# A change to a kernel

A Trainium2 kernel in raw Bass for eight cores. Each change is traced through the code before it is run; then its result is given, and at the end why.

## The inputs

From the reference program:

~~~python
D_MODEL = 1024
BATCH = 1
SEQ = 16384
DEPTH = 1
N_MEM = 256
D_MIX = D_MODEL
D_A = D_MIX // 2
D_B = D_MIX - D_A
CONV_A_W = 3
CONV_B_W = 31
D_IN_ALL = 3 * D_A + 2 * D_B
XA_HEADS = 4
XA_HEAD_DIM = D_MODEL // XA_HEADS
D_FF = int(math.ceil((8 * D_MODEL / 3) / 256) * 256)
RMS_EPS = 1e-6
LN_EPS = 1e-5
kernel_name = "hybrid_parallel_conv_groups_xattn_swiglu"
def setup_inputs(seed: int = 0) -> dict:
    key = jax.random.key(seed)
    ks = jax.random.split(key, 24)
    f32 = jnp.float32
    def w(k, shape, fan_in):
        return jax.random.normal(k, shape, f32) * (fan_in ** -0.5)
    def gain(k, n):
        return jnp.ones((n,), f32) + 0.05 * jax.random.normal(k, (n,), f32)
    return {
        "x": jax.random.normal(ks[0], (BATCH, SEQ, D_MODEL), f32),
        "mem": jax.random.normal(ks[1], (BATCH, N_MEM, D_MODEL), f32),
        "mix_pre_g": gain(ks[2], D_MODEL),
        "w_mix_in": w(ks[3], (D_MODEL, D_IN_ALL), D_MODEL),
        "conv_a_w": w(ks[4], (CONV_A_W, D_A), CONV_A_W),
        "conv_b_w": w(ks[5], (CONV_B_W, D_B), CONV_B_W),
        "conv_b_b": 0.02 * jax.random.normal(ks[6], (D_B,), f32),
        "ln_b_g": gain(ks[7], D_B),
        "ln_b_b": 0.02 * jax.random.normal(ks[8], (D_B,), f32),
        "w_mix_out": w(ks[9], (D_MIX, D_MODEL), D_MIX),
        "mix_post_g": gain(ks[10], D_MODEL),
        "xa_pre_g": gain(ks[11], D_MODEL),
        "mem_norm_g": gain(ks[12], D_MODEL),
        "w_q": w(ks[13], (D_MODEL, XA_HEADS * XA_HEAD_DIM), D_MODEL),
        "w_k": w(ks[14], (D_MODEL, XA_HEADS * XA_HEAD_DIM), D_MODEL),
        "w_v": w(ks[15], (D_MODEL, XA_HEADS * XA_HEAD_DIM), D_MODEL),
        "w_o": w(ks[16], (XA_HEADS * XA_HEAD_DIM, D_MODEL), XA_HEADS * XA_HEAD_DIM),
        "xa_post_g": gain(ks[17], D_MODEL),
        "ffn_pre_g": gain(ks[18], D_MODEL),
        "w_gate": w(ks[19], (D_MODEL, D_FF), D_MODEL),
        "w_up": w(ks[20], (D_MODEL, D_FF), D_MODEL),
        "w_down": w(ks[21], (D_FF, D_MODEL), D_FF),
        "ffn_post_g": gain(ks[22], D_MODEL),
    }
~~~

## The kernel

This version passes the check below. Parts that the changes do not touch are left out, as marked.

~~~python
from contextlib import ExitStack
import numpy as np
import concourse.bass as bass
import concourse.mybir as mybir
from concourse.bass_utils import run_bass_kernel_spmd
F32 = mybir.dt.float32
BF16 = mybir.dt.bfloat16
ALU = mybir.AluOpType
AF = mybir.ActivationFunctionType
AX = mybir.AxisListType
NCORES = 8
D = 1024
SEQ = 16384
TPC = SEQ // NCORES
NB = TPC // 128
FT = 512
NF = TPC // FT
HALO = 32
NMEM = 256
DFF = 2816
NJ = DFF // 128
# ... lines 22 to 43 left out
class Waits:
# ... lines 45 to 47 left out
    def wait_ge(self, sem, v):
        if self.passed.get(sem.name, 0) < v:
            self.e.wait_ge(sem, v)
            self.passed[sem.name] = v
def build_program():
    nc = bass.Bass("TRN2", target_bir_lowering=False)
    dr = lambda name, shape, kind="ExternalInput", dt=F32: nc.dram_tensor(name, shape, dt, kind=kind).ap()
    scr = lambda name, shape, dt: nc.dram_tensor(name, shape, dt).ap()
    x_d = dr("x", [NB, 128, D])
# ... lines 57 to 66 left out
    wout_d = dr("w_out", [128, 8, D])
# ... lines 68 to 71 left out
    wgu_d = dr("w_gu", [128, NJ, 2, 8, 128])
    wd_d = dr("w_dn", [128, NJ, D])
    out_d = dr("out", [NB, 128, D], kind="ExternalOutput")
    x2_d = scr("x2", [NB, 128, D], F32)
# ... lines 76 to 78 left out
    with ExitStack() as stack:
        def buf(name, shape, dt, off):
            nbytes = int(np.prod(shape[1:])) * (4 if dt == F32 else 2)
            assert SB_BASE + off + nbytes <= SB_END, (name, off)
            return nc.alloc_sbuf_tensor_at(name, list(shape), dt, offset=SB_BASE + off)
# ... lines 84 to 99 left out
        wqT = buf("wqT", [128, 8, D], BF16, 126976)
        wing = buf("wing", [128, 8, D], BF16, 143616)
        zc = buf("zc", [128, P, 512], BF16, 16640)
        wo = buf("wo", [128, 8, D], BF16, 143616)
        cvx = buf("cvx", [128, 4, (2 + P) * TW], BF16, 160000)
        ev = buf("ev", [128, 3, 512], F32, 178720)
        cat = buf("cat", [128, TPC], F32, 184864)
        hmT = buf("hmT", [128, 8, NMEM], BF16, 193824)
        ones = buf("ones", [128, 128], F32, 197920)
        zph = buf("zph", [128, NG, HT], BF16, 198432)
        mkb = buf("mkb", [128, GC], BF16, 198688)
        hh = buf("hh", [128, 8, HT, P], BF16, 198720)
        zh = buf("zh", [HALO, 512], BF16, 199232)
        KT = buf("KT", [128, 8, NMEM], BF16, 200704)
# ... lines 114 to 122 stand in the diff
        pb = buf("pb", [128, 2, D], BF16, 151552)
        G3 = buf("G3", [128, D], F32, 155648)
        G1 = buf("G1", [128, D], F32, 161792)
        xr = buf("xr", [128, 4, D], F32, 178176)
        tms = [buf("tm%d" % i, [128, D], F32, o) for i, o in enumerate((194560, 143360))]
        hs = buf("hs", [128, 2, D], BF16, 198656)
        junk = buf("junk", [128, D], BF16, 202752)
        hs2 = buf("hs2", [128, D], BF16, 204800)
        G2 = buf("G2", [128, D], F32, 206848)
        wgu = buf("wgu", [128, NJ, 2, 8, 128], BF16, 0)
        wd = buf("wd", [128, NJ, D], BF16, 90112)
        actb = buf("actb", [128, NJ, FT], BF16, 143360)
        sg = buf("sg", [128, 2, FT], F32, 165888)
        sgb = buf("sgb", [128, D], BF16, 165888)
        h3 = [buf("h3a", [128, 8, FT], BF16, 169984), buf("h3b", [128, 8, FT], BF16, 135168)]
# ... lines 138 to 142 left out
        st = buf("st", [128, NST, 4], F32, o + 256)
        mx = buf("mx", [128, 4, 12], F32, o + 512)
        ident = buf("ident_s", [128, 128], BF16, o + 704)
        slot = [xr[:, i, :] for i in range(4)] + [xs[:, i, :] for i in range(4)]
        hst = [hs[:, 0, :], hs[:, 1, :], hs2[:, :]]
        pp = [stack.enter_context(nc.psum_tensor("pp%d" % i, [128, 1024], F32)) for i in range(4)]
        def tbv(h):
            return pp[0][:, h * 512:(h + 1) * 512].bitcast(BF16)
        def hcols(kc, s0, s1, t0, t1):
            return hT[:, kc, :].rearrange("p (s t) -> p s t", t=TW)[:, s0:s1, t0:t1]
        def sem(name):
            return stack.enter_context(nc.semaphore(name))
        l_xT = [[sem("l_xT%d_%d" % (i, k)) for k in range(5)] for i in range(3)]
        l_wc = [sem("l_wc%d" % c) for c in range(4)]
# ... lines 157 to 166 stand in the diff
            "p_r", "p_cv", "p_glu", "p_h", "p_kv", "p_b", "p_zt", "p_conv", "p_nt"))
        p_A, p_B, p_out, p_ta, p_sc, p_tp, p_t3, p_gu = (sem(n) for n in (
            "p_A", "p_B", "p_out", "p_ta", "p_sc", "p_tp", "p_t3", "p_gu"))
        a_sq, a_lg, a_r, a_cv, a_glu, a_kv, a_cat, a_zt, a_yb, a_am, a_bm = (sem(n) for n in (
            "a_sq", "a_lg", "a_r", "a_cv", "a_glu", "a_kv", "a_cat", "a_zt", "a_yb", "a_am", "a_bm"))
        a_sqp, a_sqa, a_sq3, a_exp, a_ta, a_t3, a_sg = (sem(n) for n in (
            "a_sqp", "a_sqa", "a_sq3", "a_exp", "a_ta", "a_t3", "a_sg"))
        o_ac, o_cv, o_e, o_r, o_le, o_ln = (sem(n) for n in ("o_ac", "o_cv", "o_e", "o_r", "o_le", "o_ln"))
        d_c, d_ac, d_h, d_cv, d_z, d_wc, d_cat, d_ya = (sem(n) for n in (
            "d_c", "d_ac", "d_h", "d_cv", "d_z", "d_wc", "d_cat", "d_ya"))
        d_conv, d_st, d_ag, d_nb, d_ln, d_am, d_bm, a_ln = (sem(n) for n in (
            "d_conv", "d_st", "d_ag", "d_nb", "d_ln", "d_am", "d_bm", "a_ln"))
        d_t, d_x, d_ha, d_max, d_rec, d_p, d_pT, d_h3, d_a = (sem(n) for n in (
            "d_t", "d_x", "d_ha", "d_max", "d_rec", "d_p", "d_pT", "d_h3", "d_a"))
# ... lines 181 to 183 left out
        CVO = [(0, 0), (0, 1), (0, 2), (1, 0), (1, 1), (1, 2), (0, 3), (1, 3)]
        CVO += [(q, c) for q in range(2, NQ) for c in range(4)]
        CI = order(CVO)
        RAFTER = {(0, 2): 1, (0, 3): 2, (2, 1): 3, (3, 1): 4, (4, 1): 5}
        GS = [("g", 0), ("g", 1), ("g", 2), ("hz",), ("g", 3), ("g", 4), ("kv", 0), ("g", 5), ("g", 6), ("b", 0),
              ("g", 7), ("g", 8), ("hzp",), ("g", 9), ("g", 10), ("b", 1), ("g", 11), ("g", 12), ("g", 13), ("b", 2),
              ("g", 14), ("kv", 1), ("g", 15), ("b", 3)]
        GI = order([n for n in GS if n[0] in ("g", "hz")])
        EV = [("c",) + u for u in CVO] + [n for n in GS if n[0] in ("g", "hz")]
        EVI = order(EV)
        def ev_slot(n):
            return EVI[n] % 3
        def ev_used(n):
            return (d_z, GI[n]) if n in GI else (d_cv, CI[n[1:]])
# ... lines 198 to 204 stand in the diff
            if 0 <= s - 3 < NB:
                OUTO.append(NB + s - 3)
            if 0 <= s - 4 < NB:
                RS.append(("p", NB + s - 4))
            if s < NB:
                RS.append(("p", s))
            if 0 <= s - 4 < 4:
                RS.append(("f", s - 4))
            if s < NB:
                RS.append(("a", s))
            if 0 <= s - 4 < NB:
                DXO.append(NB + s - 4)
            if s < NB:
                DXO.append(s)
            if 0 <= s - 2 < NB:
                TO.append(("a", s - 2))
            if 0 <= s - 5 < 4:
                TO.append(("f", s - 5))
            if s in NSTEP:
                TO += [("n", NSTEP[s], 0), ("n", NSTEP[s], 1)]
            if 0 <= s - 3 < NB:
                TO.append(("p", s - 3))
        OUTO += list(range(2 * NB, 3 * NB))
        DXO += list(range(2 * NB, 3 * NB))
        for t in range(NF):
# ... lines 230 to 236 stand in the diff
        for n in GS:
            if n[0] == "kv":
                PO += [("kv", n[1], 0), ("kv", n[1], 1)]
            elif n[0] == "b":
# ... lines 241 to 249 stand in the diff
                PO.append(("gu", 0, 3))
            if 0 <= s - 3 < NB:
                PO.append(("p", NB + s - 3))
        for t in range(NF):
            PO += [("gu", t, j) for j in range(4 if t == 0 else 0, NJ)] + [("p", 2 * NB + 4 * t + b) for b in range(4)]
        PAIR = {n: 1 + i % 3 for i, n in enumerate(PO)}
        assert len(PAIR) == len(PO)
        HSO = []
        for s in range(NB):
            if 0 <= s - 4 < 4:
                HSO.append(("f", s - 4))
            HSO.append(("a", s))
        HS = {n: i % 3 for i, n in enumerate(HSO)}
        HS.update({("f", B): B % 2 for B in range(4, NB)})
        last, HS_BEFORE = {}, {}
# ... lines 265 to 271 stand in the diff
        def placed(n, s):
            nload[s] += 1
            XL[n] = (s, nload[s])
        for b in range(NB):
            placed(("r", b), b % 8)
        for t in range(NF):
            if t + 1 < NF:
                for b in range(4):
                    placed(("f", 4 * t + 4 + b), b)
            for b in range(4):
                placed(("o", 4 * t + b), b)
        for kind, frm in (("x2", "r"), ("out", "o")):
            for b in range(NB):
                s = XL[(frm, b)][0]
                nstore[s] += 1
                XS[(kind, b)] = (s, nstore[s])
        def loaded(n):
            s, k = XL[n]
            return l_x[s], 16 * k
        def stored(n):
            s, k = XS[n]
            return s_x[s], 16 * k
        def xtile(n):
            return slot[XL[n][0]]
        def rst(n):
            i = (RI[n] - 1) % NST
            return st[:, i, 0:1], st[:, i, 2:3]
        def tm_of(n):
# ... lines 300 to 305 stand in the diff
            return [(0, 2), (2, 4), (4, 6), (6, 7), (7, 8)] if t < 3 else [(0, 2), (2, 4), (4, 6), (6, 8)]
        def squares(t, k):
            return 5 * min(t, 3) + 4 * max(t - 3, 0) + k + 1
        def summed(t, k):
            return (d_ac, 5 * t + k) if t < 3 else (o_ac, 4 * (t - 3) + k)
        def takes(t, kc):
            if kc < 4:
                return 1
            if kc < 6:
                return 2
            return kc - 2 if t < 3 else 3
        def acc_of(q):
            return acc[:, q % 2, 0:2 * qn(q)]
        def acslot(j):
            return (j + 18) % NJ
        def pe_program(e):
# ... lines 322 to 325 left out
            def pair(n):
                assert PO[taken[0]] == n, (PO[taken[0]], n)
# ... lines 328 to 333 left out
            def tbank(n, freed):
                assert TO[taken[1]] == n, (TO[taken[1]], n)
# ... lines 336 to 423 left out
            def conv(k):
                p = pair(("conv", k))
# ... lines 426 to 435 left out
                i.then_inc(p_conv, 1)
# ... lines 437 to 443 left out
            def outproj(b):
                p = pair(("p", b))
                q.wait_ge(l_wout, 16)
                for n in range(2):
                    free(p, n)
                    for kc in range(8):
# ... lines 450 to 455 left out
                        i = mm(pp[p][:, n * 512:(n + 1) * 512], y, w_out[:, kc, n * 512:(n + 1) * 512], kc, 8)
                i.then_inc(p_out, 1)
                held[p] = ((d_t, DXI[b]), (d_t, DXI[b]))
            def a_mm(dc):
                p = pair(("A", dc))
                q.wait_ge(l_wq, 16)
                q.wait_ge(a_kv, 2)
                for hd in range(4):
                    if hd % 2 == 0:
                        free(p, hd // 2)
                    for e2 in range(2):
                        ec = 2 * hd + e2
                        i = mm(pp[p][:, hd * 256:(hd + 1) * 256], wqT[:, ec, dc * 128:(dc + 1) * 128], KT[:, ec, :], e2, 2)
                i.then_inc(p_A, 1)
                fr = am_done(dc)
                held[p] = (fr, fr)
            def b_mm(rc):
                p = pair(("B", rc))
                q.wait_ge(l_wo, 16)
                q.wait_ge(a_kv, 4)
                for n in range(2):
                    free(p, n)
                    for e2 in range(2):
                        ec = 2 * (rc // 2) + e2
# ... lines 480 to 486 stand in the diff
                t8(lambda kc: hst[HS[("a", i)]][:, kc * 128:(kc + 1) * 128], ("a", i), (a_ta, i + 1)).then_inc(p_ta, 1)
            def t3(B):
                q.wait_ge(d_h3, B + 1)
                t8(lambda kc: hst[HS[("f", B)]][:, kc * 128:(kc + 1) * 128], ("f", B), (a_t3, B + 1)).then_inc(p_t3, 1)
            def scores(i):
                p = pair(("s", i))
                q.wait_ge(a_ta, i + 1)
                q.wait_ge(a_am, 7)
                q.wait_ge(d_am, 1)
                for n in range(2):
                    free(p, n)
                    for kc in range(8):
                        m = mm(pp[p][:, n * 512:(n + 1) * 512], h2T[:, kc, :], Am[:, kc, n * 512:(n + 1) * 512], kc, 8)
                m.then_inc(p_sc, 1)
                held[p] = ((a_exp, 4 * i + 2), (a_exp, 4 * i + 4))
            def tp(i):
                q.wait_ge(d_p, i + 1)
                t8(lambda kc: pb[:, i % 2, kc * 128:(kc + 1) * 128], ("p", i), (d_pT, i + 1)).then_inc(p_tp, 1)
            def attn(i):
                p = pair(("p", NB + i))
                q.wait_ge(d_pT, i + 1)
                q.wait_ge(a_bm, 4)
                q.wait_ge(d_bm, 4)
                for n in range(2):
                    free(p, n)
                    for kc in range(8):
                        m = mm(pp[p][:, n * 512:(n + 1) * 512], pT[:, kc, :], Bm[:, kc, n * 512:(n + 1) * 512], kc, 8)
                m.then_inc(p_out, 1)
                held[p] = ((d_t, DXI[NB + i]), (d_t, DXI[NB + i]))
# ... lines 516 to 523 stand in the diff
                        m = mm(pp[p][:, n * 512:(n + 1) * 512], wgu[:, j, n, kc, :], h3[t % 2][:, kc, :], kc, 8)
                    m.then_inc(p_gu, 1)
                held[p] = ((a_sg, NJ * t + j + 1), (d_a, NJ * t + j + 1))
            def down(t, b):
                n0 = 2 * NB + 4 * t + b
                p = pair(("p", n0))
                for j in range(NJ):
                    q.wait_ge(d_a, NJ * t + j + 1)
                    q.wait_ge(l_wd[j // 2], 16)
                    for n in range(2):
                        if j == 0:
                            free(p, n)
                        m = mm(pp[p][:, n * 512:(n + 1) * 512], actb[:, acslot(j), b * 128:(b + 1) * 128],
                               wd[:, j, n * 512:(n + 1) * 512], j, NJ)
                m.then_inc(p_out, 1)
# ... lines 539 to 546 left out
                    glu(n[1])
                elif n[0] == "hz":
                    glu(None)
                elif n[0] == "hzp":
                    halo_z()
                elif n[0] == "kv":
                    kv(n[1])
                else:
                    b_unit(n[1])
            z_t(1)
            for k in range(8):
                conv(k)
                if k + 2 < 8:
                    z_t(k + 2)
            for dc in range(8):
# ... lines 562 to 568 stand in the diff
                    outproj(s)
                if 0 <= s - 2 < NB:
                    ta(s - 2)
                if 0 <= s - 5 < 4:
                    t3(s - 5)
                if s < NB and s != 2:
# ... lines 575 to 580 stand in the diff
                if 0 <= s - 3 < NB:
                    tp(s - 3)
                if 0 <= s - 2 < NB:
                    scores(s - 2)
                if s == 18:
                    gu(0, 3)
                if 0 <= s - 3 < NB:
                    attn(s - 3)
# ... lines 589 to 595 stand in the diff
        def act_program(e):
            q = Waits(e)
            squared = [(a_sq, 0)]
            def junk_free(sem, v):
                q.wait_ge(*squared[0])
                squared[0] = (sem, v)
            def square(t, part=None):
                n = qn(t)
                for k, (k0, k1) in enumerate(pieces(t)):
                    if part is not None and k not in part:
                        continue
                    q.wait_ge(l_xT[t % 3][k], 16 * (t // 3 + 1))
                    if t:
                        q.wait_ge(*summed(t - 1, takes(t - 1, k1 - 1 if t < NQ else 7)))
                    e.activation(out=sqs[:, k0 * n:k1 * n].rearrange("p (k n) -> p k n", n=n), in_=xTs[t % 3][:, k0:k1, 0:n],
# ... lines 611 to 647 left out
            def norm(n):
                q.wait_ge(d_nb, n + 1)
                for r in range(4 * n, 4 * n + 4):
                    e.activation(out=zc[:, r, :], in_=zc[:, r, :], func=AF.Identity, scale=lns[:, 128 + r:129 + r],
                                 bias=lns[:, 144 + r:145 + r]).then_inc(a_ln, 1)
            def silu(n, cs=range(4)):
                for c in cs:
                    q.wait_ge(p_nt, 2 * n + c // 2 + 1)
                    e.activation(out=yb[:, 4 * n:4 * n + 4, c, :],
                                 in_=tbv(TBANK[("n", n, c // 2)])[:, (c % 2) * 512:(c % 2 + 1) * 512].rearrange(
                                     "p (r t) -> p r t", t=TAU), func=AF.Silu,
                                 scale=sm[:, SM_LNG + c:SM_LNG + c + 1],
                                 bias=sm[:, SM_LNB + c:SM_LNB + c + 1]).then_inc(a_yb, 1)
            def post_sq(n):
                q.wait_ge(p_out, OUTI[n])
                if n >= 2 * NB:
                    q.wait_ge(d_a, NJ * ((n - 2 * NB) // 4 + 1))
# ... lines 665 to 667 left out
            def sqa(i):
                q.wait_ge(d_x, DXI[i])
                junk_free(a_sqa, i + 1)
                e.activation(out=junk[:, :], in_=xtile(("r", i)), func=AF.Square, scale=1.0 / 32.0,
                             accum_out=rst(("a", i))[0]).then_inc(a_sqa, 1)
            def sq3(B):
                if B < 4:
                    q.wait_ge(d_x, DXI[NB + B])
                    junk_free(a_sq3, B + 1)
                    e.activation(out=junk[:, :], in_=xtile(("r", B)), func=AF.Square, scale=1.0 / 32.0,
                                 accum_out=rst(("f", B))[0]).then_inc(a_sq3, 1)
                    return
                q.wait_ge(*loaded(("f", B)))
                q.wait_ge(*hs_read(HS_BEFORE[("f", B)]))
                e.activation(out=hst[HS[("f", B)]], in_=xtile(("f", B)), func=AF.Square, scale=1.0 / 32.0,
                             accum_out=rst(("f", B))[0]).then_inc(a_sq3, 1)
# ... lines 684 to 689 left out
            def t3c(B):
                q.wait_ge(p_t3, B + 1)
                t, b = B // 4, B % 4
                if t == 1:
                    q.wait_ge(*stored(("x2", 14)))
                    q.wait_ge(*stored(("x2", 15)))
                e.activation(out=h3[t % 2][:, :, b * 128:(b + 1) * 128], in_=tbv(TBANK[("f", B)]).rearrange(
                    "p (k n) -> p k n", n=128), func=AF.Copy).then_inc(a_t3, 1)
# ... lines 698 to 705 left out
            def silu_gu(t, j):
                k = NJ * t + j
                q.wait_ge(p_gu, 2 * k + 1)
# ... lines 709 to 747 left out
                elif n[0] == "b" and n[1] < 3:
                    tap(n[1] + 1)
            for k in range(8):
                q.wait_ge(p_zt, k + 1)
                q.wait_ge(p_b, 8 if k else 7)
                e.activation(out=zp[:, k * 8:(k + 1) * 8, HT:TW], in_=tbv(TBANK[("z", k)]).rearrange("p (g t) -> p g t", t=TAU),
                             func=AF.Copy).then_inc(a_zt, 1)
            q.wait_ge(d_c, C_G2)
            def am(dc):
                q.wait_ge(p_A, dc + 1)
                e.activation(out=Am[:, dc, :], in_=pp[PAIR[("A", dc)]][:, :], func=AF.Copy,
                             scale=sm[:, SM_G2 + dc:SM_G2 + dc + 1]).then_inc(a_am, 1)
            def bm(rc):
                q.wait_ge(p_B, rc + 1)
# ... lines 762 to 792 stand in the diff
                    silu_gu(0, 3)
            for t in range(NF):
                for j in range(NJ):
                    if t or j >= 4:
# ... lines 797 to 803 stand in the diff
        def dve_program(e):
            q = Waits(e)
            def stt(out, in0, sc, in1, op0, op1):
                return e.scalar_tensor_tensor(out=out, in0=in0, scalar=sc, in1=in1, op0=op0, op1=op1)
            def tt(out, in0, in1, op):
                return e.tensor_tensor(out=out, in0=in0, in1=in1, op=op)
            def add_squares(t, k):
                n = qn(t)
                a = acc_of(t)
                q.wait_ge(a_sq, squares(t, (1, 2, 2, 3, 4)[k - 1]))
                if k == 1:
                    if t >= 2:
                        q.wait_ge(p_r, t - 1)
                    tt(a, sqs[:, 0:2 * n], sqs[:, 2 * n:4 * n], ADD).then_inc(d_ac, 1)
# ... lines 818 to 871 left out
            def stats(n):
                q.wait_ge(d_conv, 8)
                for r in range(4 * n, 4 * n + 4):
                    e.bn_stats(out=lns[:, r * 6:r * 6 + 6], in_=zc[:, r, :]).then_inc(d_st, 1)
                for r in range(4 * n, 4 * n + 4):
                    q.wait_ge(d_st, r + 1)
                    e.bn_aggr(out=lns[:, 96 + 2 * r:98 + 2 * r], in_=lns[:, r * 6:r * 6 + 6]).then_inc(d_ag, 1)
            def nbias(n):
                q.wait_ge(o_ln, n + 1)
                mv = lns[:, 96 + 8 * n:104 + 8 * n].rearrange("p (r k) -> p r k", k=2)
                stt(lns[:, 144 + 4 * n:148 + 4 * n], mv[:, :, 0], -1.0, lns[:, 128 + 4 * n:132 + 4 * n], MUL, MUL).then_inc(d_nb, 1)
            def norm(n):
                q.wait_ge(d_nb, n + 1)
                for r in range(4 * n, 4 * n + 4):
                    e.tensor_scalar(out=zc[:, r, :], in0=zc[:, r, :], scalar1=lns[:, 128 + r:129 + r],
                                    scalar2=lns[:, 144 + r:145 + r], op0=MUL, op1=ADD).then_inc(d_ln, 1)
            def post_gain(n, g, lg):
                q.wait_ge(p_out, OUTI[n])
# ... lines 890 to 900 left out
            def ha(i):
# ... lines 902 to 905 left out
                e.tensor_scalar(out=hst[HS[("a", i)]], in0=xtile(("r", i)), scalar1=rst(("a", i))[1], scalar2=None,
                                op0=MUL).then_inc(d_ha, 1)
            def h3x(B):
                q.wait_ge(o_r, RI[("f", B)])
                q.wait_ge(l_g2, 16)
                b = HS_BEFORE[("f", B)]
                if b is not None:
                    q.wait_ge(*hs_read(b))
                stt(hst[HS[("f", B)]], xtile(("r", B) if B < 4 else ("f", B)), rst(("f", B))[1], G2[:, :], MUL, MUL).then_inc(d_h3, 1)
# ... lines 915 to 923 left out
            def act_mul(t, j):
                k = NJ * t + j
                q.wait_ge(a_sg, k + 1)
                q.wait_ge(p_gu, 2 * k + 2)
                if t and j == 0:
                    q.wait_ge(p_out, OUTI[2 * NB + 4 * t - 1])
# ... lines 930 to 972 left out
            for n in GS:
# ... lines 974 to 988 left out
                for k in range(parts.get(n, 0)):
# ... lines 990 to 1002 left out
                    conv_a(3, 2)
            q.wait_ge(l_cb, 16)
            for k in range(8):
                q.wait_ge(p_conv, k + 1)
                tt(zc[:, :, k * 64:(k + 1) * 64].rearrange("p r (g c) -> p g r c", c=GC),
                   pp[PAIR[("conv", k)]][:, :].rearrange("p (g r c) -> p g r c", r=P, c=GC),
                   cb[:, k * 64:(k + 1) * 64].rearrange("p (g c) -> p g c", c=GC).unsqueeze(2).broadcast_to(
                       [128, 8, P, GC]), ADD).then_inc(d_conv, 1)
            def bm(rc):
                q.wait_ge(p_B, rc + 1)
                e.tensor_copy(out=Bm[:, rc, :], in_=pp[PAIR[("B", rc)]][:, :]).then_inc(d_bm, 1)
            stats(0)
            q.wait_ge(p_A, 6)
            e.tensor_scalar(out=Am[:, 5, :], in0=pp[PAIR[("A", 5)]][:, :], scalar1=sm[:, SM_G2 + 5:SM_G2 + 6],
# ... lines 1017 to 1029 stand in the diff
                if 0 <= s - 4 < NB:
                    post_gain(NB + s - 4, G3, l_g3)
# ... lines 1032 to 1037 stand in the diff
                    q.wait_ge(p_tp, s - 2)
                    if s > 3:
                        q.wait_ge(p_out, OUTI[NB + s - 4])
# ... lines 1041 to 1048 stand in the diff
                    q.wait_ge(p_sc, s - 1)
                    e.tensor_reduce(out=mx[:, (s - 2) % 4, 0:4], in_=pp[PAIR[("s", s - 2)]][:, :].rearrange(
# ... lines 1051 to 1058 stand in the diff
                for j in range(NJ):
                    if t or j >= 4:
                        act_mul(t, j)
                    if t + 1 < NF and j in (10, 13, 16, 19):
                        h3x(4 * t + 4 + (j - 10) // 3)
                for b in range(4):
                    n = 2 * NB + 4 * t + b
                    post_gain(n, G4, l_g4)
                    post_add(n, ("o", 4 * t + b))
        def pool_program(e):
            q = Waits(e)
            steps = [0]
            def rstd(n):
                ss, r = rst(n)
                if n[0] == "p":
# ... lines 1074 to 1091 left out
                    q.wait_ge(a_sq, squares(t, k))
                    q.wait_ge(*summed(t, k - 1))
                    e.tensor_tensor(out=a, in0=a, in1=sqs[:, 2 * k * n:2 * (k + 1) * n], op=ADD).then_inc(o_ac, 1)
                q.wait_ge(*summed(t, 3))
                e.tensor_tensor(out=a[:, 0:n], in0=a[:, 0:n], in1=a[:, n:2 * n], op=ADD).then_inc(o_ac, 1)
            def edge(c):
                q.wait_ge(d_cv, CI[(NQ - 1, c)])
                v = cvx[:, c, :].rearrange("p (s t) -> p s t", t=TW)
                e.tensor_copy(out=v[:, 0:2, HT:TW], in_=v[:, P:P + 2, HT - 1:TW - 1]).then_inc(o_cv, 1)
            def ln_rstd(n):
                mv = lns[:, 96 + 8 * n:104 + 8 * n].rearrange("p (r k) -> p r k", k=2)
                r = lns[:, 128 + 4 * n:132 + 4 * n]
                q.wait_ge(d_ag, 4 * n + 4)
                e.tensor_scalar(out=r, in0=mv[:, :, 1], scalar1=LN_EPS, scalar2=None, op0=ADD).then_inc(o_le, 1)
# ... lines 1106 to 1112 stand in the diff
                e.dma_start(out=winc[:, c], in_=winc_d[:, c]).then_inc(l_wc[c], 16)
            q.wait_ge(l_xT[0][2], 16)
            load_c(0)
            load_c(1)
            load_c(2)
            q.wait_ge(l_xT[1][2], 16)
            load_c(3)
            add_squares(3)
            for k in range(4):
                e.dma_start(out=wing[:, 2 * k:2 * k + 2, :], in_=wing_d[:, 2 * k:2 * k + 2, :]).then_inc(l_wg[k], 16)
            add_squares(4)
            e.dma_start(out=wsb[:], in_=wsm_d).then_inc(l_wsm, 16)
            e.dma_start(out=wkv[:], in_=wk_d).then_inc(l_wk, 16)
            e.dma_start(out=winb[:], in_=winb_d).then_inc(l_wb, 16)
            add_squares(NQ)
            for c in range(4):
                edge(c)
            q.wait_ge(p_kv, 8)
            e.dma_start(out=wkv[:], in_=wv_d).then_inc(l_wv, 16)
            q.wait_ge(p_kv, 16)
# ... lines 1133 to 1144 stand in the diff
                if s < NB:
                    rstd(("p", s))
                for j in GUL.get(s, []):
                    if j == 4:
                        q.wait_ge(p_nt, 8)
# ... lines 1150 to 1158 stand in the diff
                        load_wd(m)
                if 0 <= s - 4 < 4:
# ... lines 1161 to 1172 stand in the diff
            for t in range(NF):
                if t + 1 < NF:
                    for b in range(4):
                        rstd(("f", 4 * t + 4 + b))
                for b in range(4):
                    rstd(("p", 2 * NB + 4 * t + b))
        def sp_program(e):
            q = Waits(e)
            def load(n, src):
                s, k = XL[n]
                e.dma_start(out=slot[s], in_=src).then_inc(l_x[s], 16)
            def store(n, dst):
                s, k = XS[n]
                e.dma_start(out=dst, in_=slot[s]).then_inc(s_x[s], 16)
# ... lines 1187 to 1198 left out
                q.wait_ge(d_h, 8 * (t - 2))
                columns(t)
            q.wait_ge(d_z, GI[("hz",)])
            for t in range(HT):
                e.dma_start(out=zh_d[t:t + 1, :].rearrange("t (s c) -> (t s) c", c=512), in_=zh[t * P:(t + 1) * P, :]).then_inc(s_zh, 16)
            q.wait_ge(s_zh, 16 * HT)
            q.wait_ge(p_r, NQ + 1)
            for t in range(HT):
                e.dma_start(out=zT[t:t + 1, :, :, :], in_=zh_d[t:t + 1, :].rearrange("t (s g c) -> t g s c", g=NG, c=GC)).then_inc(l_zT, 16)
            q.wait_ge(d_h, 8 * NQ + 8)
            e.dma_start(out=cb[:], in_=cb_d).then_inc(l_cb, 16)
            q.wait_ge(d_cat, 8)
            e.dma_start(out=G1[:], in_=gain_d[GN_MIXPOST]).then_inc(l_g1, 16)
            q.wait_ge(d_ya, 8)
# ... lines 1213 to 1221 stand in the diff
                q.wait_ge(d_x, DXI[NB + i])
                store(("x2", i), x2_d[i])
                if i + 8 < NB:
                    q.wait_ge(*stored(("x2", i)))
                    if i < 4:
                        q.wait_ge(d_h3, i + 1)
                    load(("r", i + 8), x_d[i + 8])
            q.wait_ge(a_sqp, DXI[2 * NB - 1])
            q.wait_ge(p_t3, 4)
            e.dma_start(out=G4[:], in_=gain_d[GN_FFPOST]).then_inc(l_g4, 16)
            for t in range(NF):
                if t + 1 < NF:
                    for b in range(4):
                        B = 4 * t + 4 + b
                        q.wait_ge(*stored(("x2", B)))
                        if t == 0:
                            q.wait_ge(*stored(("x2", 8 + b)))
                        else:
                            q.wait_ge(*stored(("out", B - 8)))
                        load(("f", B), x2_d[B])
                for b in range(4):
                    B = 4 * t + b
# ... lines 1244 to 1249 stand in the diff
                    if b >= 2:
                        q.wait_ge(d_x, DXI[2 * NB + B - 2])
                        store(("out", B - 2), out_d[B - 2])
                for b in (2, 3):
                    q.wait_ge(d_x, DXI[2 * NB + 4 * t + b])
                    store(("out", 4 * t + b), out_d[4 * t + b])
            for s in range(4):
                q.wait_ge(s_x[s], 16 * nstore[s])
        with nc.Block() as block:
            block.tensor(pe_program)
            block.scalar(act_program)
            block.vector(dve_program)
            block.gpsimd(pool_program)
            block.sync(sp_program)
    return nc
_PROGRAM = None
def kernel(x, mem, mix_pre_g, w_mix_in, conv_a_w, conv_b_w, conv_b_b, ln_b_g, ln_b_b,
# ... lines 1267 to 1301 left out
    gu = np.stack([kmaj(w_gate).reshape(128, 8, NJ, 128), kmaj(w_up).reshape(128, 8, NJ, 128)], axis=0)
    w_gu = c_(gu.transpose(1, 3, 0, 2, 4))
    shared = {
# ... lines 1305 to 1307 left out
        "w_out": kmaj(w_mix_out), "w_k": kmaj(w_k), "w_v": kmaj(w_v), "w_qT": kmaj(f(w_q).T), "w_o": kmaj(w_o),
# ... lines 1309 to 1326 left out
~~~

## The check

Each version is built for the chip and then run in the instruction-level simulator with its race detector on. The run must end, and the outputs must be finite and agree with the reference within bounds. A version can fail by a data race, a semaphore race, a deadlock, NaN or inf, wrong values, a read of memory that it has not written, or a refusal by the build. The simulator fills memory that was never written with NaN and refuses most reads of bytes that still belong to an earlier tile.

## Change 1, to the kernel above

~~~diff
--- before.py
+++ after.py
@@ -114,9 +114,9 @@
         idf = buf("idf", [128, 128], F32, 200704)
         cb = buf("cb_s", [128, 512], F32, 42112)
         VT = buf("VT", [128, 8, NMEM], BF16, 206848)
-        Bm = buf("Bm", [128, 8, D], BF16, 77824)
+        Bm = buf("Bm", [128, 8, D], BF16, 110592)
         Am = buf("Am", [128, 8, D], BF16, 94208)
-        w_out = buf("w_out_s", [128, 8, D], BF16, 110592)
+        w_out = buf("w_out_s", [128, 8, D], BF16, 77824)
         xs = buf("xs", [128, 4, D], F32, 126976)
         h2T = buf("h2T", [128, 8, 128], BF16, 147456)
         pT = buf("pT", [128, 8, 128], BF16, 149504)
@@ -157,10 +157,11 @@
         l_wg = [sem("l_wg%d" % k) for k in range(4)]
         l_wb = sem("l_wb")
         l_wk, l_wv, l_wq, l_wo, l_wout = sem("l_wk"), sem("l_wv"), sem("l_wq"), sem("l_wo"), sem("l_wout")
-        l_gu = [sem("l_gu%d" % j) for j in range(NJ)]
+        l_gu = [sem("l_gu%d" % j) for j in range(NJ // 2)]
         l_wd = [sem("l_wd%d" % j) for j in range(NJ // 2)]
         l_x = [sem("l_x%d" % s) for s in range(8)]
         s_x = [sem("s_x%d" % s) for s in range(8)]
+        l_h3 = [sem("l_h3_%d" % b) for b in range(4)]
         l_sm, l_id, l_cb, l_wsm, l_zT, s_zh = (sem(n) for n in ("l_sm", "l_id", "l_cb", "l_wsm", "l_zT", "s_zh"))
         l_g1, l_g2, l_g3, l_g4 = sem("l_g1"), sem("l_g2"), sem("l_g3"), sem("l_g4")
         p_r, p_cv, p_glu, p_h, p_kv, p_b, p_zt, p_conv, p_nt = (sem(n) for n in (
@@ -198,7 +199,10 @@
         STEPS = range(20)
         OUTO, RS, TO, DXO = [], [], [("R", q) for q in range(6)], []
         TO += [("z", k) for k in range(8)] + [("n", 0, 0), ("n", 0, 1)]
-        NSTEP = {2: 1, 5: 2, 7: 3}
+        NSTEP = {3: 1, 4: 2, 9: 3}
+        STATS = {0: 1, 2: 2, 6: 3}
+        NBIAS = {1: 1, 3: 2, 7: 3}
+        BMD, BMA = [0, 1, 3, 5], [2, 4, 6, 7]
         for s in STEPS:
             if s < NB:
                 OUTO.append(s)
@@ -230,7 +234,8 @@
             if t + 1 < NF:
                 RS += [("f", 4 * t + 4 + b) for b in range(4)]
             RS += [("p", 2 * NB + 4 * t + b) for b in range(4)]
-        TO += [("f", B) for B in range(4, NB)]
+        TD = 4
+        TO += [("f", B) for B in range(4, TD)]
         OUTI, RI, DXI = order(OUTO), order(RS), order(DXO)
         TBANK = {n: i % 2 for i, n in enumerate(TO)}
         PO = [("c",) + u for u in CVO]
@@ -241,9 +246,11 @@
                 PO += [("b", n[1], 0), ("b", n[1], 1)]
             else:
                 PO.append(n)
-        PO += [("conv", k) for k in range(8)] + [("A", dc) for dc in range(8)] + [("B", rc) for rc in range(8)]
+        PO += [("conv", k) for k in range(8)] + [("A", dc) for dc in range(8)] + [("B", rc) for rc in range(4)]
         for s in range(19):
             PO.append(("p", s) if s < NB else ("gu", 0, s - NB))
+            if s == 0:
+                PO += [("B", rc) for rc in range(4, 8)]
             if 0 <= s - 2 < NB:
                 PO.append(("s", s - 2))
             if s == 18:
@@ -265,7 +272,11 @@
         for n in HSO + [("f", B) for B in range(4, NB)]:
             HS_BEFORE[n] = last.get(HS[n])
             last[HS[n]] = n
+        def turned(B):
+            return l_h3[B % 4], 16 * ((B - TD) // 4 + 1)
         def hs_read(n):
+            if n[0] == "f" and n[1] >= TD:
+                return turned(n[1])
             return (p_ta if n[0] == "a" else p_t3), n[1] + 1
         XL, XS = {}, {}
         nload, nstore = [0] * 8, [0] * 8
@@ -300,6 +311,8 @@
             return tms[n // NB % 2]
         def am_done(dc):
             return (d_am, 1) if dc == 5 else (a_am, dc + 1 if dc < 5 else dc)
+        def gu_loaded(j):
+            return l_gu[j % (NJ // 2)], 16 * (j // (NJ // 2) + 1)
         def qn(q):
             return QW if q < NQ else NMEM
         def pieces(t):
@@ -480,7 +493,7 @@
                         i = mm(pp[p][:, n * 512:(n + 1) * 512], VT[:, ec, (rc % 2) * 128:(rc % 2 + 1) * 128],
                                wo[:, ec, n * 512:(n + 1) * 512], e2, 2)
                 i.then_inc(p_B, 1)
-                fr = (d_bm, rc // 2 + 1) if rc % 2 else (a_bm, rc // 2 + 1)
+                fr = (d_bm, BMD.index(rc) + 1) if rc in BMD else (a_bm, BMA.index(rc) + 1)
                 held[p] = (fr, fr)
             def ta(i):
                 q.wait_ge(d_ha, i + 1)
@@ -516,8 +529,12 @@
             def gu(t, j):
                 p = pair(("gu", t, j))
                 if j == 0:
-                    q.wait_ge(a_t3, 4 * t + 4)
-                q.wait_ge(l_gu[j], 16)
+                    if 4 * t < TD:
+                        q.wait_ge(a_t3, 4 * t + 4)
+                    else:
+                        for b in range(4):
+                            q.wait_ge(*turned(4 * t + b))
+                q.wait_ge(*gu_loaded(j))
                 for n in range(2):
                     free(p, n)
                     for kc in range(8):
@@ -562,7 +579,7 @@
                 a_mm(dc)
             n_t(0, 0)
             n_t(0, 1)
-            for rc in range(8):
+            for rc in range(4):
                 b_mm(rc)
             for s in range(19):
                 if s == 2:
@@ -575,6 +592,9 @@
                     outproj(s)
                 elif s >= NB:
                     gu(0, s - NB)
+                if s == 0:
+                    for rc in range(4, 8):
+                        b_mm(rc)
                 if s in NSTEP:
                     n_t(NSTEP[s], 0)
                     n_t(NSTEP[s], 1)
@@ -589,7 +609,7 @@
             for t in range(NF):
                 for j in range(4 if t == 0 else 0, NJ):
                     gu(t, j)
-                    if t + 1 < NF and j in (12, 15, 18, 21):
+                    if 4 * t + 4 < TD and j in (12, 15, 18, 21):
                         t3(4 * t + 4 + (j - 12) // 3)
                 for b in range(4):
                     down(t, b)
@@ -762,31 +782,32 @@
                 e.activation(out=Bm[:, rc, :], in_=pp[PAIR[("B", rc)]][:, :], func=AF.Copy).then_inc(a_bm, 1)
             for dc in (0, 1, 2, 3, 4, 6, 7):
                 am(dc)
-            bm(0)
-            silu(0, (0, 1))
+            silu(0)
             bm(2)
-            silu(0, (2, 3))
-            bm(4)
-            bm(6)
             for s in STEPS:
                 if 0 <= s - 4 < NB:
                     post_sq(NB + s - 4)
                 if 0 <= s - 2 < NB:
                     tac(s - 2)
+                if s == 2:
+                    sqa(1)
                 if 0 <= s - 5 < 4:
                     t3c(s - 5)
                 if s < NB:
                     post_sq(s)
                 elif s < 19:
                     silu_gu(0, s - NB)
+                if s == 0:
+                    for rc in BMA[1:]:
+                        bm(rc)
                 if s in NSTEP:
                     silu(NSTEP[s])
                 if 0 <= s - 4 < 4:
                     sq3(s - 4)
-                if s < NB:
+                if s < NB and s != 1:
                     sqa(s)
-                if s in (4, 6):
-                    norm(s // 2)
+                if NBIAS.get(s, 0) > 1:
+                    norm(NBIAS[s])
                 if 0 <= s - 2 < NB:
                     softmax_exp(s - 2)
                 if s == 18:
@@ -797,7 +818,7 @@
                         silu_gu(t, j)
                     if t + 1 < NF and j in (10, 13, 16, 19):
                         sq3(4 * t + 4 + (j - 10) // 3)
-                    if t + 1 < NF and j in (12, 15, 18, 21):
+                    if 4 * t + 4 < TD and j in (12, 15, 18, 21):
                         t3c(4 * t + 4 + (j - 12) // 3)
                 for b in range(4):
                     post_sq(2 * NB + 4 * t + b)
@@ -1017,13 +1038,9 @@
                             scalar2=None, op0=MUL).then_inc(d_am, 1)
             nbias(0)
             norm(0)
-            stats(1)
+            bm(0)
             bm(1)
             bm(3)
-            nbias(1)
-            norm(1)
-            bm(5)
-            bm(7)
             for s in STEPS:
                 if 0 <= s - 3 < NB:
                     p_norm(s - 3)
@@ -1032,6 +1049,8 @@
                     post_add(NB + s - 4, ("r", s - 4))
                 if s < NB:
                     post_gain(s, G1, l_g1)
+                    if s == 0:
+                        bm(5)
                 elif s < 19:
                     act_mul(0, s - NB)
                 if 0 <= s - 3 < NB:
@@ -1041,8 +1060,12 @@
                     e.tensor_copy(out=pT[:, :, :], in_=tbv(TBANK[("p", s - 3)]).rearrange("p (k n) -> p k n", n=128)).then_inc(d_pT, 1)
                 if s < NB:
                     post_add(s, ("r", s))
-                if s in (4, 6):
-                    nbias(s // 2)
+                if s in NBIAS:
+                    nbias(NBIAS[s])
+                if s == 1:
+                    norm(1)
+                if s == 0:
+                    stats(1)
                 if 0 <= s - 4 < 4:
                     h3x(s - 4)
                 if 0 <= s - 2 < NB:
@@ -1051,8 +1074,8 @@
                         "p (h n) -> p h n", h=4), axis=AX.X, op=ALU.max, negate=True).then_inc(d_max, 1)
                 if s < NB:
                     ha(s)
-                if s in (3, 5):
-                    stats((s + 1) // 2)
+                if s in STATS and s:
+                    stats(STATS[s])
                 if s == 18:
                     act_mul(0, 3)
             for t in range(NF):
@@ -1106,7 +1129,9 @@
                 q.wait_ge(o_le, n + 1)
                 e.tensor_tensor(out=r, in0=r, in1=epsc[:, 0:1].broadcast_to([128, 4]), op=POW).then_inc(o_ln, 1)
             def load_gu(j):
-                e.dma_start(out=wgu[:, j], in_=wgu_d[:, j]).then_inc(l_gu[j], 16)
+                if j >= NJ // 2:
+                    q.wait_ge(*gu_loaded(j - NJ // 2))
+                e.dma_start(out=wgu[:, j], in_=wgu_d[:, j]).then_inc(gu_loaded(j)[0], 16)
             def load_wd(m):
                 e.dma_start(out=wd[:, 2 * m:2 * m + 2, :], in_=wd_d[:, 2 * m:2 * m + 2, :]).then_inc(l_wd[m], 16)
             def load_c(c):
@@ -1133,12 +1158,11 @@
             e.dma_start(out=wqT[:], in_=wq_d).then_inc(l_wq, 16)
             q.wait_ge(p_glu, 2 * len(GI))
             e.dma_start(out=wo[:], in_=wo_d).then_inc(l_wo, 16)
-            q.wait_ge(p_conv, 8)
+            q.wait_ge(p_conv, 3)
             e.dma_start(out=w_out[:], in_=wout_d).then_inc(l_wout, 16)
             ln_rstd(0)
-            ln_rstd(1)
-            GUL = {1: [0], 2: [1], 3: [2], 4: [3], 8: [4, 5], 9: [6, 7], 10: [8, 9], 11: [10]}
-            GUL.update({12: [11, 15], 13: [12, 16], 14: [13], 15: [17], 16: [14, 18]})
+            GUL = {1: [0], 2: [1], 3: [2], 4: [3], 10: [4, 5], 11: [6, 7], 12: [8, 9]}
+            GUL.update({13: [10, 11], 14: [15, 12], 15: [16, 13], 16: [17, 14, 18]})
             for s in STEPS:
                 if 0 <= s - 4 < NB:
                     rstd(("p", NB + s - 4))
@@ -1150,9 +1174,11 @@
                     if j >= 11:
                         q.wait_ge(p_out, OUTI[4 * ((j - 11) % 4) + 3])
                     load_gu(j)
-                if s == 16:
-                    for m in (5, 6, 7, 8):
-                        load_wd(m)
+                if s == 17:
+                    q.wait_ge(p_out, OUTI[NB - 1])
+                    for j in range(19, NJ):
+                        load_gu(j)
+                    load_wd(0)
                 if s == 18:
                     q.wait_ge(p_sc, NB)
                     for m in (1, 2, 3, 4):
@@ -1161,12 +1187,11 @@
                     rstd(("f", s - 4))
                 if s < NB:
                     rstd(("a", s))
-                if s in (3, 5):
-                    ln_rstd((s + 1) // 2)
+                if s in STATS:
+                    ln_rstd(STATS[s])
             q.wait_ge(p_out, OUTI[2 * NB - 1])
-            for j in range(19, NJ):
-                load_gu(j)
-            load_wd(0)
+            for m in (5, 6, 7, 8):
+                load_wd(m)
             for m in (9, 10):
                 q.wait_ge(*stored(("x2", 12 + m - 9)))
                 load_wd(m)
@@ -1213,9 +1238,10 @@
             for b in range(4):
                 load(("r", b), x_d[b])
             q.wait_ge(p_A, 8)
-            for b in range(4, 8):
+            load(("r", 4), x_d[4])
+            q.wait_ge(p_B, 8)
+            for b in range(5, 8):
                 load(("r", b), x_d[b])
-            q.wait_ge(p_B, 8)
             e.dma_start(out=G3[:], in_=gain_d[GN_XAPOST]).then_inc(l_g3, 16)
             e.dma_start(out=G2[:], in_=gain_d[GN_FFPRE]).then_inc(l_g2, 16)
             for i in range(NB):
@@ -1244,6 +1270,13 @@
                     q.wait_ge(*stored(("x2", B)))
                     if t + 1 < NF:
                         q.wait_ge(d_h3, B + 5)
+                        if B + 4 >= TD:
+                            q.wait_ge(p_gu, 2 * NJ * t)
+                            if t == 0:
+                                q.wait_ge(*stored(("x2", 14)))
+                                q.wait_ge(*stored(("x2", 15)))
+                            e.dma_start_transpose(out=h3[(t + 1) % 2][:, :, b * 128:(b + 1) * 128],
+                                                  in_=hst[HS[("f", B + 4)]]).then_inc(turned(B + 4)[0], 16)
                     else:
                         q.wait_ge(*stored(("out", B - 4)))
                     load(("o", B), x2_d[B])
~~~

### Trace

1. Hunks in order.
 - Bm moves to byte 110592 and w_out to 77824, 16384 bytes each.
 - l_gu shrinks to 11 semaphores; l_h3[4] is new.
 - NSTEP, STATS, NBIAS, BMD, BMA replace the old step numbers.
 - TO loses f4..f15 (TD = 4).
 - PO puts B4..B7 after p0.
 - `turned`, `hs_read` and `gu_loaded` are new or altered.
 - PE: B frees, gu waits, B order, t3 guard.
 - ACT: silu, bm, sqa(1), norm and t3c placement.
 - DVE: bm, stats, nbias, norm placement.
 - Pool: load_gu wait, w_out after p_conv 3, GUL, wd order.
 - SP: r5..r7 after p_B 8; DMA transposes into h3.

2. Who holds the new bytes? wgu is 4096 bytes per j, so w_out (77824..94208) is j 19..21 plus wd m 0 (90112..94208). Am (94208..110592) is m 1..4, Bm (110592..126976) is m 5..8. New loads: j 19..21 and m 0 after `q.wait_ge(p_out, OUTI[NB - 1])`, the last outproj; m 1..4 after p_sc 16; m 5..8 after OUTI[2 * NB - 1], the last attn. All three follow the last reader.

3. Is w_out at p_conv 3 too early? The declaration of wconv is left out. cvx's span gives TW 130 with P 16, so a group holds 8 channels by 16 phases. Three 128-column bf16 blocks for 64 groups would make 49152 bytes, which is exactly 77824..126976, ending where wqT starts. At 6144 bytes per conv unit, three units free 18432, to 96256, past 94208. The number 3 fits a group-major layout, but the printed lines do not prove it. Bm and Am are written only after all eight convs on PE.

4. B4..B7 now read wo (143616..160000) and VT (206848..210944) in step 0. Who overwrites these? G3 and G2 come after `q.wait_ge(p_B, 8)`. h2T, pT, pb and tm1 are first written in steps 2 to 4, behind later PE work. r4 lands in xs[0] (126976), wqT's bytes, after p_A 8. Closed.

5. PSUM pairs, taking NQ as 5: the first 50 entries, then conv 50..57, A 58..65, B0..B3 66..69, p0 70, B4..B7 71..74, p1 75, p2 76, s0 77. Three entries apart share a pair. B3 follows B0 (d_bm 1), p0 follows B1 (d_bm 2), B4 follows B2 (a_bm 1), B5 follows B3 (d_bm 3), B6 follows p0 (d_t), B7 follows B4 (a_bm 2). p1 follows B5 (d_bm 4), p2 follows B6 (a_bm 3), s0 follows B7 (a_bm 4). DVE runs bm 0, 1, 3, then post_gain(0) and bm 5; ACT runs bm 2, post_sq(0), bm 4, 6, 7. These match BMD and BMA, whichever offset the first entries have. B6 waits for post_gain(0), which needs only outproj(0), its square and G1, all issued before. No cycle; attn's a_bm 4 and d_bm 4 remain the totals.

6. Does the deferred sqa(1) block? Pool step 1 and DVE ha(1) wait for it. ACT reaches it after tac(0), which needs PE ta(0), after outproj(2), which needs a_bm 3 and silu(0); ta(0) needs d_ha 1 from DVE step 0. None needs ha(1). The order of squares and of RS is unchanged.

7. LayerNorm. stats(1) runs in DVE step 0, ln_rstd(1) ends Pool step 0, nbias(1) and norm(1) run in DVE step 1, n_t(1) in PE step 3, silu(1) in ACT step 3, outproj(4) in step 4. Group 2: stats step 2, ln_rstd step 2, nbias and ACT norm step 3, n_t step 4. Group 3: 6, 6, 7, 9, before outproj(12). ACT still normalises groups 2 and 3 only, so d_ln and a_ln counts stay.

8. T banks: a0 16, a1 17, n10 18, n11 19, p0 20, a2 21, n20 22, n21 23, p1 24. n10 waits for tac(0), n11 for tac(1), p0 for the first half of silu(1), n20 for pT copy 0, n21 for tac(2). ACT does tac before silu in each step and PE issues in TO's order. Step 9 follows the same pattern: n30 waits for pT copy 5, from DVE step 8. No cycle.

9. Shared l_gu: could one wait be met by two loads? j and j+11 share a semaphore, but load_gu(j ≥ 11) first executes `q.wait_ge(*gu_loaded(j - NJ // 2))`. The Trainium skill warns that two DMAs in flight on one semaphore make partial counts ambiguous; this wait keeps them apart. GUL plus 19..21 covers 0..21 once each; j 15 precedes 12, but its partner 4 was loaded in step 10. p_nt 8 at step 10 follows n_t(3) at step 9. j 14 and 18 wait for outproj(15).

10. DMA transpose legality. The source is hs[:, B % 2] bf16 [128, 1024] in SBUF, the destination h3 [128, 8, 128] in SBUF, issued from SP. The Trainium skill asks for HWDGE, two-byte data, partitions a multiple of 16, an SBUF destination and 32-byte alignment: 198656, 135168 and 169984 are multiples of 32, and b steps 256 bytes (SB_BASE is not printed). Transposes come from one queue only, so its warning about two transposing streams does not apply. The natural 3-D reading, out[p, k, n] = in[n, 128k + p], is what t8 plus t3c produced; the builder's handling of that shape is not printed.

11. Order around the transpose. Source: `q.wait_ge(d_h3, B + 5)` covers h3x(B + 4). Reuse of hs: f6's predecessor is f4, so h3x(6) and sq3(6) wait turned(4) = l_h3[0] ≥ 16; f4 and f5 follow a14 and a15 through p_ta. Destination: at t = 0, h3b covers xs[2] and xs[3], slots 6 and 7, last used by x2 14 and 15, both waited for. At t = 1, h3a was read by gu(0, ·) and `p_gu, 2 * NJ * t` = 44 covers all of it; at t = 2, 88 covers gu(1, ·). Reader: gu(t, 0) waits all four turned values, 16, 32, 48.

12. Can two transposes on l_h3[0] be in flight? B = 8 needs d_h3 9. h3x(8) comes after h3x(6) on DVE, which waited for l_h3[0] ≥ 16. B = 9 follows h3x(7), which waited on turned(5); B = 10 follows h3x(8), which waited on turned(6). Ordered.

13. SP deadlock at tile t? b = 0 waits h3x(4t + 4) at j 10. b = 1 likewise at j 13. h3x(4t + 6) waits turned(4t + 4), already issued. At b = 2 SP transposes and loads o before waiting for d_x of down(t, 0), whose o tile was loaded at b = 0. b = 3 then issues the last transpose, which gu(t + 1, 0) needs after down(t, 3); down needs d_a, the l_wd loads and the pair frees, none of which waits for that transpose. p_t3 4 and a_t3 4 remain reachable, since B 0..3 still use PE. No cycle.

14. Weighing. No printed line yields a fault. The riskiest access is the transpose into h3, closed by `q.wait_ge(*turned(4 * t + b))` on the reader and the p_gu and stored waits on the writer. Residual risk is the builder's view of the 3-D transpose, then wconv's layout behind p_conv 3. The forecast is a pass.

Verdict before the run: it passes the check (chance of passing: 77 in 100).

### Result

The version passed the check. It also gave the right result on a Trainium2 chip.

## Why change 1 passed

A near version failed with a data race:

~~~text
RaceCondition: Single-core race (core 0)
READ(Bm_78) without proper synchronization with prior op WRITE(wd_95) that updates l_wd5 to 16, but this READ only waited on l_wd5 >= 0. The prior op is SDMA packets on SWDGE queue 0 (qPoolDynamic) engines 0,1,2,3,4,5,6,7,8,9,10,11,12,13,14,15 (#34 on engine 0).
Prior Instruction I-7749 :  PL DMACopy out=[dt.bfloat16@wd_95_set+10240:[[22528, 128], [1, 2048]]] in=[dt.float32@w_dn_set+10240:[[22528, 128], [1, 2048]]] queue=qPoolDynamic mode=Copy oob_is_err=True cce_op=AluOpType.bypass single_packet=False ant_dge_precooked=False  update:S[l_wd5]+=16
[cut]
~~~

From that version to this one:

~~~diff
--- before.py
+++ after.py
@@ -1175,7 +1175,9 @@
                         q.wait_ge(p_out, OUTI[4 * ((j - 11) % 4) + 3])
                     load_gu(j)
-                if s == 16:
-                    for m in (5, 6, 7, 8):
-                        load_wd(m)
+                if s == 17:
+                    q.wait_ge(p_out, OUTI[NB - 1])
+                    for j in range(19, NJ):
+                        load_gu(j)
+                    load_wd(0)
                 if s == 18:
                     q.wait_ge(p_sc, NB)
@@ -1189,7 +1191,6 @@
                     ln_rstd(STATS[s])
             q.wait_ge(p_out, OUTI[2 * NB - 1])
-            for j in range(19, NJ):
-                load_gu(j)
-            load_wd(0)
+            for m in (5, 6, 7, 8):
+                load_wd(m)
             for m in (9, 10):
                 q.wait_ge(*stored(("x2", 12 + m - 9)))
~~~

The near version broke at the swap of `Bm` and `w_out`. One `wd` pair takes 4096 bytes from 90112, so m 5 to 8 fill 110592 to 126976. Those bytes held `w_out` before and hold `Bm` now. `Bm` is read by every `attn`, the last being attn(15) in PE step 18.

This version loads m 5 to 8 only after `q.wait_ge(p_out, OUTI[2 * NB - 1])`, the count the last `attn` raises. The bytes at 77824 are refilled with j 19 to 21 and m 0 after `q.wait_ge(p_out, OUTI[NB - 1])`, the last `outproj`.

The near version kept `if s == 16:` with `for m in (5, 6, 7, 8):`. Its message names `Bm_78` against a `wd_95` write at offset 10240, which is m 5, on `l_wd5`. At that point Pool has waited for outproj(15), through j 14 and 18, while attn(13) to attn(15) belong to PE steps 16 to 18. The exact read is cut; likely it is one of these.

In the kernel before the change the same load was protected because it overwrote `w_out`, already finished. The deciding rule, from the code and the message, is that a load over reused bytes waits for the last reader of those bytes in their present owner.

The trace in hindsight. The forecast was right. Step 2 decided it: it recomputed the three regions and matched each refill to its last reader, including m 5 to 8 after the last `attn`. Step 14 ranked the transpose into `h3` as riskiest, while the near version broke at `Bm`, which step 2 had closed. Step 3 rested on the left-out declaration of `wconv`, step 10 on the unprinted `SB_BASE` and the builder's view of the 3-D transpose, and step 5 partly on `post_gain`'s left-out lines. The pass settles these for the checker; the correct chip run agrees for the transpose's values.

To carry over. When two buffers exchange addresses, list every later load that refills either range and check that its wait counts the last reader of those bytes in the new occupant, not in the old one.
